# A change to a kernel

A Trainium2 kernel in raw Bass. Each change is traced through the code before it is run; then its result is given, and at the end why.

## The inputs

From the reference program:

~~~python
D_MODEL = 1024
BATCH = 1
SEQ = 512
DEPTH = 2
CHUNK = 64
MEM_LEN = 256
Q_BLOCK = 128
RMS_EPS = 1e-6
NEG_INF = -1e30
FOX_HEAD_DIM = 64
FOX_HEADS = (D_MODEL // 2) // FOX_HEAD_DIM
DIFF_QK_DIM = 64
DIFF_V_DIM = 2 * DIFF_QK_DIM
DIFF_HEADS = (D_MODEL // 2) // DIFF_V_DIM
ATTN_IN_WIDTH = 3 * FOX_HEADS * FOX_HEAD_DIM + FOX_HEADS + DIFF_HEADS * (4 * DIFF_QK_DIM + DIFF_V_DIM)
MLSTM_HEADS = 4
MLSTM_V_DIM = D_MODEL // MLSTM_HEADS
MLSTM_QK_DIM = MLSTM_V_DIM // 2
MLSTM_CONV = 4
MLSTM_IN_WIDTH = 2 * MLSTM_HEADS * MLSTM_QK_DIM + 2 * MLSTM_HEADS * MLSTM_V_DIM + 2 * MLSTM_HEADS
XATTN_HEADS = 4
XATTN_HEAD_DIM = D_MODEL // XATTN_HEADS
D_FF = 256 * math.ceil(8 * D_MODEL / 3 / 256)
FFN_CONV = 3
N_EVEN = (DEPTH + 1) // 2
N_ODD = DEPTH // 2
DEPTH_2 = 1
A_WIDTH = D_MODEL // 2
A_HEAD = 64
A_HEADS = A_WIDTH // A_HEAD
A_DECAY_RANK = 64
A_ICLR_RANK = 64
A_GATE_RANK = 128
GN_EPS = 64e-5
B_WIDTH = D_MODEL // 2
B_BLOCKS = 8
B_BLOCK = B_WIDTH // B_BLOCKS
def setup_inputs(seed=0):
    out = dict(first_inputs(seed))
    for name, value in second_inputs(seed + 1).items():
        if name != "x":
            out[name + "_2"] = value
    return out
def setup_inputs(seed=0):
    import zlib
    import numpy as np
    out = dict(_drawn_inputs(seed))
    spreads = {}
    factors = {'xattn_norm': 8.0,
     'mem_norm': 3.641,
     'diff_lk1': 4.104,
     'diff_lq2': 4.137,
     'mlstm_b_i': 62.53,
     'mlstm_head_norm': 3.059,
     'w2_2': 2.888,
     'a0_2': 3.747,
     'lnx_g_2': 8.0,
     'lnx_b_2': 18.074,
     'b_rgate_2': 26.23,
     'b_igate_2': 6.768,
     'b_rg_2': 8.49,
     'b_re_2': 10.85,
     'g_final_2': 9.606,
     'conv_b_2': 2.695,
     'g_ffn_2': 2.857,
     'b_ada_f_2': 3.122}
    for name, (base, spread) in spreads.items():
        noise = np.random.default_rng([zlib.crc32(name.encode()), seed]).standard_normal(out[name].shape)
        drawn = base * np.exp(spread * noise) if base else spread * noise
        out[name] = __import__('jax').numpy.asarray(drawn.astype(out[name].dtype))
    for name, factor in factors.items():
        out[name] = (out[name] * factor).astype(out[name].dtype)
    return out
~~~

## The kernel

This version passes the check below. Parts that the changes do not touch are left out, as marked.

~~~python
import math
from contextlib import ExitStack
import concourse.bass as bass
import numpy as np
from concourse import mybir
ACT = mybir.ActivationFunctionType
ALU = mybir.AluOpType
AX = mybir.AxisListType
F32 = mybir.dt.float32
F32R = mybir.dt.float32r
I32 = mybir.dt.int32
P = 128
T = 512
D = 1024
# ... lines 15 to 35 left out
GROUPS, PER_GROUP, EXPERTS, FE = 4, 8, 32, 256
ROWS_AHEAD = 4
CAP = HALF
MORE = 2 * T // CAP
MOE_TILES = EXPERTS + MORE
STEPS = MOE_TILES // 2
MAIN_PLACE = tuple(e + e // 2 for e in range(EXPERTS))
MORE_PLACE = tuple(3 * o + 2 for o in range(MORE))
# ... lines 44 to 71 left out
def first_loads(sp, units, skip=0):
# ... lines 73 to 78 left out
    def __init__(self, eng, sem, i=0, per=0):
        self.eng, self.sem, self.base, self.n = eng, sem, i * per, 0
# ... lines 81 to 85 left out
class Core:
    def __init__(self, nc, ctx, A, where):
        self.nc, self.A, self.where = nc, A, where
        self.signals_of = None
        def sb(name, shape, dt=F32):
            return ctx.enter_context(nc.sbuf_tensor(name, shape, dt))
# ... lines 92 to 112 left out
        slots, slots_r = zip(*(two_names(nc, ctx, f"weights{s}", [P, SLOT]) for s in range(SLOTS)))
        self.ring = WeightRing(list(slots), list(slots_r), [ctx.enter_context(nc.semaphore(f"weights_ready{s}")) for s in range(SLOTS)])
        self.bank = [ctx.enter_context(nc.psum_tensor(f"bank{b}", [P, 512], F32)) for b in range(8)]
    def flag(self, ctx, name):
# ... lines 117 to 120 left out
        self.signals.append(s.num)
# ... lines 122 to 131 left out
        sem = lambda name: self.flag(ctx, name)
        sb = lambda name, shape, dt=F32: ctx.enter_context(nc.sbuf_tensor(f"{tag}_{name}", shape, dt))
# ... lines 134 to 453 left out
def stage_dense_residual(g, units, coming, src, gate=None, columns=None, gain=None, early=True, prepare=False, moe=None):
# ... lines 455 to 457 left out
    with ExitStack() as ctx:
        sem, sb = g.stage(ctx, f"dense{units.base[0]}")
# ... lines 460 to 489 left out
        def _(sp):
            def both(i, more=()):
                for b in range(2):
                    sp.wait_ge(w_split, 2 * i + b - 1)
                    units.load(sp, i, b)
                    for s in more[2 * b:2 * b + 2]:
# ... lines 496 to 511 left out
            if moe is not None:
                for e in range(2, 4):
                    moe.load_up(sp, e)
                    moe.load_down(sp, e)
# ... lines 516 to 622 left out
UNITS = FOX_PAIRS + DIFF_HEADS
# ... lines 624 to 632 left out
def stage_attention(g, units, coming):
# ... lines 634 to 644 left out
    with ExitStack() as ctx:
        sem, sb = g.stage(ctx, "attention")
# ... lines 647 to 691 left out
        def _(pe):
# ... lines 693 to 793 left out
            for u in range(UNITS):
                more = u + 1 < UNITS
# ... lines 796 to 799 left out
                if more:
# ... lines 801 to 803 left out
                if more:
                    project(u + 1, 1)
                turn(u, 0)
                if more:
# ... lines 808 to 812 left out
        def _(act):
# ... lines 814 to 873 left out
            for u in range(UNITS):
                more = u + 1 < UNITS
# ... lines 876 to 878 left out
                if more:
# ... lines 880 to 885 left out
                if more:
# ... lines 887 to 1001 left out
def stage_cross_attention(g, units, coming, layer):
# ... lines 1003 to 1007 left out
    with ExitStack() as ctx:
        sem, sb = g.stage(ctx, f"cross{layer}")
        norm = Norm(g, ctx, g.cols(f"xattn_norm{layer}", KT), lo=two_names(nc, ctx, f"xattn{layer}_xn_lo", [P, KT, T]))
        mem_scaled, mem_rounded, mem_split = (sem(n) for n in ("mem_scaled", "mem_rounded", "mem_split"))
        w_rounded, w_split = [[sem(f"w_{what}{s}") for s in range(3)] for what in ("rounded", "split")]
# ... lines 1013 to 1271 left out
def stage_ffn_up(g, units, coming, layer, h):
# ... lines 1273 to 1275 left out
    with ExitStack() as ctx:
        sem, sb = g.stage(ctx, f"up{layer}")
        y = sb("y", [P, 4, T])
        norm = Norm(g, ctx, g.cols(f"ffn_norm{layer}", KT), lo=two_names(nc, ctx, f"up{layer}_xn_lo", [P, KT, T]), early=IN_BANK)
# ... lines 1280 to 1364 left out
def stage_mlstm(g, units, coming):
# ... lines 1366 to 1371 left out
    with ExitStack() as ctx:
        sem, sb = g.stage(ctx, "mlstm")
        norm = Norm(g, ctx, g.cols("mix_norm1", KT), lo=two_names(nc, ctx, "mlstm_xn_lo", [P, KT, T]), early=IN_BANK)
        w_rounded, w_split = [[sem(f"w_{what}{s}") for s in range(3)] for what in ("rounded", "split")]
# ... lines 1376 to 1564 left out
        def _(act):
# ... lines 1566 to 1592 left out
            def weights(i, kb):
# ... lines 1594 to 1598 left out
            def head(i, later):
# ... lines 1600 to 1611 left out
                for kb in range(2):
                    weights(i, kb)
                if later:
                    round_weights(i + 1, QK)
                for kb in range(2, TT):
                    weights(i, kb)
# ... lines 1618 to 1632 left out
        def _(pool):
            def rest(i, s, more=0):
                pool.wait_ge(w_rounded[s], i + more + 1)
# ... lines 1636 to 1746 left out
        sem, sb = g.stage(ctx, f"modulation{first}")
# ... lines 1748 to 1786 left out
        sb = lambda name, shape: ctx.enter_context(nc.sbuf_tensor(f"rec_{name}", shape, F32))
# ... lines 1788 to 1795 left out
        sb = lambda name, shape: ctx.enter_context(nc.sbuf_tensor(f"rec_{name}", shape, F32))
# ... lines 1797 to 1805 left out
        sem, sb = g.stage(ctx, "recurrent_in")
# ... lines 1807 to 1953 left out
def stage_recurrent_gates(g, rec, rw, units):
# ... lines 1955 to 1960 left out
    with ExitStack() as ctx:
        sem, sb = g.stage(ctx, "recurrent_gates")
        xc_done, xc_read, weights_scaled, low_done, low_ready, up_done, up_read = (
            sem(n) for n in ("xc_done", "xc_read", "weights_scaled", "low_done", "low_ready", "up_done", "up_read"))
# ... lines 1965 to 1983 left out
        def _(pe):
# ... lines 1985 to 1992 left out
            def up(n):
                _, _, weights, source, _, _ = ups[n]
# ... lines 1995 to 1998 left out
                nc.tensor.matmul(g.bank[RING[n % len(RING)]][:, :], weights, source, start=True, stop=True).then_inc(up_done, 1)
# ... lines 2000 to 2018 left out
            for n in range(2 * AT):
                up(n)
# ... lines 2021 to 2028 left out
            for n in range(2 * AT, 3 * AT):
                up(n)
        @block.scalar
        def _(act):
# ... lines 2033 to 2048 left out
            for n, (out, m, _, _, f, bias) in enumerate(ups):
# ... lines 2050 to 2052 left out
                act.wait_ge(up_done, n + 1)
                more = {} if bias is None else {"bias": g.col(bias, m)}
                nc.scalar.activation(out[:, m, :], g.bank[RING[n % len(RING)]][:, :], f, **more).then_inc(up_read, 1)
# ... lines 2056 to 2118 left out
def stage_rwkv_chunks(g, rec, rw):
# ... lines 2120 to 2126 left out
    with ExitStack() as ctx:
        sem, sb = g.stage(ctx, "chunks")
        S = [sb(f"S{p}", [P, PAIRS, C]) for p in TWO]
# ... lines 2130 to 2142 left out
        for p in TWO:
# ... lines 2144 to 2161 left out
            chunks.append(w)
# ... lines 2163 to 2362 left out
        sem, sb = g.stage(ctx, "merge")
# ... lines 2364 to 2551 left out
class Experts:
    UP, DOWN = 4 * 2 * FE, D
    def __init__(self, nc, ctx, g, A, rkv):
        sb = lambda name, shape, dt=F32: ctx.enter_context(nc.sbuf_tensor(f"moe_{name}", shape, dt))
        sem = lambda name: ctx.enter_context(nc.semaphore(f"moe_{name}"))
# ... lines 2557 to 2560 left out
        self.more_up, self.more_down = sb("more_up", [P, 2, MORE], I32), sb("more_down", [P, MORE], I32)
        self.more_end = sb("more_end", [P, EXPERTS])
# ... lines 2563 to 2568 left out
        slots = [*ring[0:2], *freed, ring[2], *(sb(f"weights{i}", [P, SLOT])[:, :] for i in range(3))]
        last = g.xn[:, :, :].rearrange("p k n -> p (k n)")
        ups, downs = [t[:, 0:self.UP] for t in slots], [t[:, self.UP:SLOT] for t in slots]
# ... lines 2572 to 2576 left out
        self.w_up, self.w_down = A["experts_up"], A["experts_down"]
    def gather(self, pool, n):
        pool.indirect_dma_start(out=self.gather_rows[n % ROWS_AHEAD], out_offset=None, in_=self.rows,
                                in_offset=bass.IndirectOffsetOnAxis(ap=self.token[:, n:n + 1], axis=0),
                                bounds_check=T - 1, oob_is_err=False).then_inc(self.gathered[n % ROWS_AHEAD], 16)
    def load_up(self, sp, e):
        for s in range(2):
            sp.dma_start(self.main_ups[e % 4][s], self.w_up[(2 * e + s) * P:(2 * e + s + 1) * P, :]).then_inc(self.up_ready[e % 4], 16)
    def load_down(self, sp, e):
        for j in range(2):
            sp.dma_start(self.main_downs[e % 4][j], self.w_down[e * P:(e + 1) * P, j * D:(j + 1) * D]).then_inc(self.down_ready[e % 4], 16)
def stage_router(g, moe):
    nc = g.nc
    LOGITS = GROUPS + EXPERTS
    with ExitStack() as ctx:
        sem, sb = g.stage(ctx, "router")
# ... lines 2593 to 2608 left out
        hot = sb("hot", [P, 2, TT, EXPERTS])
        both = sb("both", [P, TT, EXPERTS])
        earlier = sb("earlier", [P, P])
        more, more_start = sb("more", [P, EXPERTS]), sb("more_start", [P, EXPERTS])
        own_place, jump = sb("own_place", [P, EXPERTS]), sb("jump", [P, EXPERTS])
        limits = sb("limits", [P, T // CAP - 1])
        over, beyond_tile = sb("over", [P, EXPERTS, T // CAP - 1]), sb("beyond_tile", [P, 2 * TT, T // CAP - 1])
        picked = sb("picked", [P, 2, TT, EXPERTS])
# ... lines 2617 to 2625 left out
        def _(sp):
            for e in range(2):
                moe.load_up(sp, e)
                moe.load_down(sp, e)
# ... lines 2630 to 2634 left out
        def _(pe):
# ... lines 2636 to 2657 left out
            for t in range(TT):
                for s in range(t + 1):
                    nc.tensor.matmul(g.bank[1][:, t * EXPERTS:(t + 1) * EXPERTS], (earlier if s == t else g.ones)[:, :],
                                     both[:, s, :], start=(s == 0), stop=(s == t))
            for t in range(TT):
                mm = nc.tensor.matmul(g.bank[1][:, TT * EXPERTS:(TT + 1) * EXPERTS], g.ones[:, :], both[:, t, :],
# ... lines 2664 to 2684 left out
        def _(dve):
# ... lines 2686 to 2693 left out
            def one_hot_max(values, top, out, n):
                do(v.tensor_reduce(top, values, AX.X, ALU.max))
                do(v.tensor_tensor(out, values, last(top, n), ALU.is_ge))
                do(v.tensor_scalar(out, out, -float(n), float(n), ALU.mult, ALU.add))
                do(v.tensor_tensor(out, out, iota(n).unsqueeze(1).broadcast_to([P, TT, n]), ALU.add))
                do(v.tensor_reduce(first[:, :], out, AX.X, ALU.min))
                do(v.tensor_tensor(out, iota(n).unsqueeze(1).broadcast_to([P, TT, n]), last(first[:, :], n), ALU.is_equal))
            do(v.scalar_tensor_tensor(earlier[:, :], g.causal_T[:, :], 0.0, g.ident[:, :], ALU.is_equal, ALU.subtract))
            dve.wait_ge(logits_done, 1)
            do(v.tensor_tensor(logits[:, :, :], g.bank[0][:, 0:TT * LOGITS].rearrange("p (t n) -> p t n", n=LOGITS),
                               g.cols("b_router", LOGITS).unsqueeze(1).broadcast_to([P, TT, LOGITS]), ALU.add))
            groups = logits[:, :, 0:GROUPS]
            one_hot_max(groups, top[:, :], group[:, :, :], GROUPS)
            v.tensor_tensor(exps[:, :, :], groups, last(top[:, :], GROUPS), ALU.subtract).then_inc(to_exp, 1)
            do(v.tensor_tensor(parts[:, :, :, :], logits[:, :, GROUPS:LOGITS].rearrange("p t (g e) -> p t g e", e=PER_GROUP),
                               last(group[:, :, :], PER_GROUP), ALU.mult))
            do(v.tensor_reduce(inside[:, :, :], parts[:, :, :, :].rearrange("p t g e -> p t e g"), AX.X, ALU.add))
            one_hot_max(inside[:, :, :], best[:, 0, :], here[:, 0, :, :], PER_GROUP)
            do(v.scalar_tensor_tensor(inside[:, :, :], here[:, 0, :, :], -3e38, inside[:, :, :], ALU.mult, ALU.add))
            one_hot_max(inside[:, :, :], best[:, 1, :], here[:, 1, :, :], PER_GROUP)
            v.tensor_tensor(second[:, :], best[:, 1, :], best[:, 0, :], ALU.subtract).then_inc(to_exp, 1)
            for c in range(2):
                do(v.tensor_tensor(hot[:, c, :, :].rearrange("p t (g e) -> p t g e", e=PER_GROUP), last(group[:, :, :], PER_GROUP),
                                   here[:, c, :, :].unsqueeze(2).broadcast_to([P, TT, GROUPS, PER_GROUP]), ALU.mult))
            v.tensor_tensor(both[:, :, :], hot[:, 0, :, :], hot[:, 1, :, :], ALU.add).then_inc(chosen, 1)
            dve.wait_ge(exp_done, 2)
            do(v.tensor_reduce(total[:, :], exps[:, :, :], AX.X, ALU.add))
            do(v.scalar_tensor_tensor(total[:, :], second[:, :], 1.0, total[:, :], ALU.add, ALU.mult))
            do(v.reciprocal(moe.weight[:, 0, :], total[:, :]))
            do(v.tensor_tensor(moe.weight[:, 1, :], moe.weight[:, 0, :], second[:, :], ALU.mult))
            pick = lambda out, of: (do(v.tensor_tensor(picked[:, :, :, :], hot[:, :, :, :], of, ALU.mult)),
                                    do(v.tensor_reduce(out[:, :, :], picked[:, :, :, :], AX.X, ALU.add)))
            of_expert = lambda a: a.unsqueeze(1).unsqueeze(1).broadcast_to([P, 2, TT, EXPERTS])
            pick(expert, of_expert(g.cols("main_place", EXPERTS)))
            do(v.tensor_scalar(own_place[:, :], g.cols("main_place", EXPERTS), -1.0, -1.0, ALU.mult, ALU.add))
            do(v.tensor_scalar(limits[:, :], iota(T // CAP - 1), float(CAP), float(CAP), ALU.mult, ALU.add))
            dve.wait_ge(counted, 1)
            ranks = g.bank[1][:, 0:TT * EXPERTS].rearrange("p (t e) -> p t e", e=EXPERTS)
            counts = g.bank[1][:, TT * EXPERTS:(TT + 1) * EXPERTS]
            tiles = T // CAP - 1
            do(v.tensor_tensor(over[:, :, :], last(counts, tiles), limits[:, :].unsqueeze(1).broadcast_to([P, EXPERTS, tiles]), ALU.is_gt))
            do(v.tensor_reduce(more[:, :], over[:, :, :], AX.X, ALU.add))
            do(v.tensor_tensor_scan(moe.more_end[:, :], g.ones[:, 0:EXPERTS], more[:, :], 0.0, ALU.mult, ALU.add))
            do(v.tensor_tensor(more_start[:, :], moe.more_end[:, :], more[:, :], ALU.subtract))
            do(v.scalar_tensor_tensor(jump[:, :], more_start[:, :], 3.0, own_place[:, :], ALU.mult, ALU.add))
            pick(slot, ranks.unsqueeze(1).broadcast_to([P, 2, TT, EXPERTS]))
            pick(start, of_expert(jump[:, :]))
            flat = lambda a: a[:, :, :].rearrange("p c t -> p (c t)")
            do(v.tensor_tensor(beyond_tile[:, :, :], last(flat(slot), tiles), limits[:, :].unsqueeze(1).broadcast_to([P, 2 * TT, tiles]),
                               ALU.is_ge))
            do(v.tensor_reduce(flat(past), beyond_tile[:, :, :], AX.X, ALU.add))
            do(v.scalar_tensor_tensor(slot[:, :, :], past[:, :, :], -float(CAP), slot[:, :, :], ALU.mult, ALU.add))
            do(v.scalar_tensor_tensor(start[:, :, :], past[:, :, :], 3.0, start[:, :, :], ALU.mult, ALU.add))
            do(v.scalar_tensor_tensor(start[:, :, :], past[:, :, :], 0.0, start[:, :, :], ALU.is_gt, ALU.mult))
            do(v.tensor_tensor(expert[:, :, :], expert[:, :, :], start[:, :, :], ALU.add))
            do(v.tensor_tensor(by_slot[:, :, :], iota(CAP).unsqueeze(1).broadcast_to([P, 2 * TT, CAP]), last(flat(slot), CAP), ALU.is_equal))
            for n in range(2 * TT):
                v.tensor_scalar(by_tile[:, n, :], iota(MOE_TILES), expert[:, n // TT, n % TT:n % TT + 1], g.col("pair_number", n),
                                ALU.is_equal, ALU.mult).then_inc(placed, 1)
            dve.wait_ge(table_done, 1)
            do(v.tensor_scalar(empty[:, :], g.bank[7][:, 0:STEPS], 0.0, g.col("beyond"), ALU.is_equal, ALU.mult))
            do(v.scalar_tensor_tensor(place[:, :], g.bank[7][:, 0:STEPS], -1.0, empty[:, :], ALU.add, ALU.add))
            do(v.tensor_copy(moe.pair[:, :], place[:, :]))
            v.tensor_scalar(moe.token[:, :], moe.pair[:, :], 1, None, ALU.logical_shift_right).then_inc(token_ready, 1)
        @block.gpsimd
        def _(pool):
            pool.wait_ge(stored, 16 * TT)
            pool.wait_ge(token_ready, 1)
            for n in range(ROWS_AHEAD):
                moe.gather(nc.gpsimd, n)
def after(eng, semaphore, count):
    if not isinstance(count, int) or count > 0:
        eng.wait_ge(semaphore, count)
def stage_experts(g, moe, out_ap):
    nc = g.nc
    halves = (slice(0, HALF), slice(HALF, P))
    main_at, more_at = ({place: i for i, place in enumerate(places)} for places in (MAIN_PLACE, MORE_PLACE))
    main_step, more_step = [p // 2 for p in MAIN_PLACE], [p // 2 for p in MORE_PLACE]
    with ExitStack() as ctx:
        sem, sb = g.stage(ctx, "experts")
# ... lines 2774 to 2780 stand in the diff
        back_turned, back_read = sem("back_turned"), sem("back_read")
        down_done, out_read_act, out_read_dve = sem("down_done"), sem("out_read_act"), sem("out_read_dve")
# ... lines 2783 to 2789 stand in the diff
        diagonals, tile_turned, added = sem("diagonals"), sem("tile_turned"), sem("added")
        tile_squared, meaned, rooted, inverted, scaled, final_act, final_dve, stored, table = (
            sem(n) for n in ("tile_squared", "meaned", "rooted", "inverted", "scaled", "final_act", "final_dve", "stored", "root_table"))
        pairs = moe.pair_rows.rearrange("(t p c) n -> t p (c n)", p=P, c=2)
        pair_rows = [moe.slots[t][:, 0:2 * D] for t in range(TT)]
        diagonal = [[sb(f"diagonal{c}_{t}", [P, P])[:, :] for t in range(TT)] for c in range(2)]
        squares = [moe.slots[4 + t][:, D:2 * D] for t in range(TT)]
        roots = [moe.slots[4 + t][:, 2 * D:2 * D + P] for t in range(TT)]
        inverse = [moe.slots[4 + t][:, 2 * D + P:2 * D + 2 * P] for t in range(TT)]
        x_of = [g.x[:, :, t * P:(t + 1) * P] for t in range(TT)]
        y_of = [g.mix[:, :, t * P:(t + 1) * P] for t in range(TT)]
        silu, act_in, back = sb("silu", [P, FE]), sb("act", [P, FE]), sb("back", [P, 2, P])
# ... lines 2802 to 2812 stand in the diff
                sp.dma_start(pair_rows[t], pairs[t]).then_inc(loaded[t], 16)
            for t in range(TT):
                sp.wait_ge(final_act, t + 1)
                sp.wait_ge(final_dve, t + 1)
                sp.dma_start(out_ap[:, :, t * P:(t + 1) * P], g.mix[:, :, t * P:(t + 1) * P]).then_inc(stored, 16)
            sp.wait_ge(stored, 16 * TT)
        @block.gpsimd
# ... lines 2820 to 2830 stand in the diff
                                             bounds_check=EXPERTS * P - 1, oob_is_err=False).then_inc(more_down_ready[o % 2], 16)
            for here in more_ups:
                nc.gpsimd.memset(here, 0.0).then_inc(cleared, 1)
# ... lines 2834 to 2840 stand in the diff
                load_more_down(o)
            for n in range(STEPS):
                if n + ROWS_AHEAD < STEPS:
                    pool.wait_ge(turned, 2 * n + 2)
                    moe.gather(nc.gpsimd, n + ROWS_AHEAD)
                for o in range(MORE - 1):
                    if more_step[o] == n + 1:
                        load_more_up(o + 1)
                pool.wait_ge(out_read_act, n + 1)
                pool.wait_ge(out_read_dve, n + 1)
                nc.gpsimd.indirect_dma_start(out=moe.pair_rows, out_offset=bass.IndirectOffsetOnAxis(ap=moe.pair[:, n:n + 1], axis=0),
                                             in_=out[n % 2], in_offset=None,
                                             bounds_check=2 * T - 1, oob_is_err=False).then_inc(scattered[n % 2], 16)
                for o in range(MORE - 2):
                    if more_step[o] == n:
                        pool.wait_ge(down_done, 2 * n + 2)
                        load_more_down(o + 2)
            for b in range(2):
                pool.wait_ge(scattered[b], 16 * STEPS // 2)
        @block.tensor
        def _(pe):
            def turn(n):
                pe.wait_ge(gathered[n % ROWS_AHEAD], 16 * (n // ROWS_AHEAD) + 16)
                after(pe, turn_read_act, n)
                after(pe, turn_read_dve, n)
                for k in range(KT):
                    mm = nc.tensor.transpose(g.bank[k // 4][:, k % 4 * P:(k % 4 + 1) * P], rows[n % ROWS_AHEAD][:, k * P:(k + 1) * P],
                                             g.ident[:, :])
                    if k % 4 == 3:
                        mm.then_inc(turned, 1)
            def up(n):
                pe.wait_ge(turn_read_act, n + 1)
                pe.wait_ge(turn_read_dve, n + 1)
                weights, more = [], None
                for place in (2 * n, 2 * n + 1):
                    if place in main_at:
                        e = main_at[place]
                        pe.wait_ge(moe.up_ready[e % 4], 32 * (e // 4) + 32)
# ... lines 2879 to 2888 stand in the diff
                    if k == KT // 2 - 1:
                        mm.then_inc(up_half_done, 1)
                mm.then_inc(up_done, 1)
            def turn_back(n):
                pe.wait_ge(product_done, n + 1)
                for j in range(2):
                    mm = nc.tensor.transpose(g.bank[4][:, j * P:(j + 1) * P], act_in[:, j * P:(j + 1) * P], g.ident[:, :])
                mm.then_inc(back_turned, 1)
            def down(n):
                pe.wait_ge(back_read, n + 1)
                after(pe, out_read_act, n)
                after(pe, out_read_dve, n)
                weights = []
                for place in (2 * n, 2 * n + 1):
                    if place in main_at:
                        e = main_at[place]
                        pe.wait_ge(moe.down_ready[e % 4], 32 * (e // 4) + 32)
                        weights.append(moe.main_downs[e % 4])
                    else:
                        o = more_at[place]
                        pe.wait_ge(more_down_ready[o % 2], 16 * (o // 2) + 16)
                        weights.append([moe.more_downs[o % 2][:, j * D:(j + 1) * D] for j in range(2)])
                for h in range(2):
                    for j in range(2):
                        for half, w in zip(halves, weights):
                            mm = nc.tensor.matmul(g.bank[5 + h][half, :], back[:, j, half], w[j][:, h * T:(h + 1) * T],
                                                  start=(j == 0), stop=(j == 1))
                    mm.then_inc(down_done, 1)
            turn(0)
            up(0)
            turn(1)
            for n in range(STEPS):
                turn_back(n)
                if n + 1 < STEPS:
                    up(n + 1)
                if n + 2 < STEPS:
                    turn(n + 2)
                down(n)
            def turn_tile(t):
                pe.wait_ge(loaded[t], 16)
                if t == 0:
                    pe.wait_ge(diagonals, 2 * TT)
                for h in range(2):
                    after(pe, added, 2 * (t - 2) + h + 1 if t >= 2 else 0)
                    for j in range(4):
                        k = 4 * h + j
                        for c in range(2):
                            mm = nc.tensor.matmul(g.bank[2 * (t % 2) + h][:, j * P:(j + 1) * P],
                                                  pair_rows[t][:, c * D + k * P:c * D + (k + 1) * P], diagonal[c][t],
                                                  start=(c == 0), stop=(c == 1))
                    mm.then_inc(tile_turned, 1)
            def mean(t):
                pe.wait_ge(tile_squared, t + 1)
                for k in range(KT):
                    mm = nc.tensor.matmul(g.bank[4 + t][:, 0:P], g.mean_all[:, :], squares[t][:, k * P:(k + 1) * P],
                                          start=(k == 0), stop=(k == KT - 1))
                mm.then_inc(meaned, 1)
            turn_tile(0)
            for t in range(TT):
                if t + 1 < TT:
                    turn_tile(t + 1)
                mean(t)
        @block.scalar
        def _(act):
            def read_turned(n):
                act.wait_ge(turned, 2 * n + 1)
                after(act, up_done, n - 1)
                nc.scalar.activation(xt[n % 2][:, 0:4, :].rearrange("p k n -> p (k n)"), g.bank[0][:, :], ACT.Copy).then_inc(turn_read_act, 1)
            def read_up(n):
                act.wait_ge(up_done, n + 1)
                after(act, product_done, n)
                nc.scalar.activation(silu[:, :], g.bank[2 + n % 2][:, 0:FE], ACT.Silu).then_inc(silu_done, 1)
            read_turned(0)
            read_turned(1)
            read_up(0)
            for n in range(STEPS):
                if n + 2 < STEPS:
                    read_turned(n + 2)
                if n + 1 < STEPS:
                    read_up(n + 1)
                act.wait_ge(down_done, 2 * n + 1)
# ... lines 2970 to 2995 left out
        def _(dve):
            def read_turned(n):
                dve.wait_ge(turned, 2 * n + 2)
                after(dve, up_done, n - 1)
# ... lines 3000 to 3004 left out
            def load_rows():
# ... lines 3006 to 3011 left out
                do(v.tensor_tensor(ended, moe.more_end[:, :].unsqueeze(1).broadcast_to([P, MORE, EXPERTS]),
                                   numbers.unsqueeze(2).broadcast_to([P, MORE, EXPERTS]), ALU.is_le))
                do(v.tensor_reduce(which, ended, AX.X, ALU.add))
                for out, rows_each, first_row in ((moe.more_up[:, 0, :], 2 * P, 0), (moe.more_up[:, 1, :], 2 * P, P), (moe.more_down[:, :], P, 0)):
# ... lines 3016 to 3023 left out
            for n in range(STEPS):
                dve.wait_ge(back_turned, n + 1)
                after(dve, down_done, 2 * n)
# ... lines 3027 to 3031 left out
                dve.wait_ge(down_done, 2 * n + 2)
# ... lines 3033 to 3078 left out
def lay_out(v):
# ... lines 3080 to 3083 left out
    for l in range(2):
        for n in ("mix", "xattn", "mem", "ffn"):
            table.append((f"{n}_norm{l}", as_columns(v[f"{n}_norm"][l])))
        table.append((f"ffn_conv{l}", as_columns(np.concatenate([v["ffn_conv_w"][l].reshape(-1), v["ffn_conv_b"][l]]))))
    w = v["attn_w_in"][0]
    table.append(("w_forget", by_partition(w[:, 1536:1544])))
    table.append(("fox_bf", padded_column(v["attn_fox_bf"][0])))
    table.append(("diff_l", np.concatenate([padded_column(v[n][0]) for n in ("diff_lq1", "diff_lk1", "diff_lq2", "diff_lk2")], 1)))
    table.append(("subln", as_columns(v["diff_subln"][0])))
# ... lines 3093 to 3095 left out
    for l in range(2):
# ... lines 3097 to 3099 left out
        up = v["ffn_w_up"][l]
        cut = [side(up[:, P * u:P * u + P], up[:, FF + P * u:FF + P * u + P]) for u in range(FT)]
        a[f"w_up{l}"] = units_of([cut[n:n + 2] for n in range(0, FT, 2)])
# ... lines 3103 to 3110 left out
def lay_out_mlstm(v, a, table):
    w = v["mlstm_w_in"][0]
    table.append(("w_gates", by_partition(w[:, 2048:2056])))
    table.append(("mlstm_b", padded_column(np.concatenate([v["mlstm_b_i"][0], v["mlstm_b_f"][0]]))))
    table.append(("conv_qk", as_columns(v["mlstm_conv_qk"][0])))
    table.append(("head_norm", as_columns(v["mlstm_head_norm"][0])))
# ... lines 3117 to 3120 left out
def lay_out_second(v, a, table):
    for name in ("mu_rkv", "w0", "a0", "k_k", "k_a", "lnx_g", "lnx_b", "conv_b", "b_rgate", "b_igate", "lam",
                 "g_mix", "g_ffn", "mu_wag", "r_k"):
        table.append((name, as_columns(v[f"{name}_2"][0])))
    table.append(("final_norm", as_columns(v["final_norm"])))
    table.append(("g_final", as_columns(v["g_final_2"])))
    a["c_row"] = np.broadcast_to(v["c_2"].reshape(1, D), (P, D))
    table.append(("b_ada", np.concatenate([as_columns(v["b_ada_2"][0]), as_columns(v["b_ada_f_2"])], 1)))
    table.append(("conv_w", as_columns(v["conv_w_2"][0])))
    s, t = np.arange(CHUNK)[:, None], np.arange(CHUNK)[None, :]
    twice = lambda m: np.concatenate([m, m], 0).astype(np.float32)
    table.append(("eye", twice(s == t)))
    table.append(("tri", np.concatenate([twice(s < t), twice(s <= t)], 1)))
    table.append(("levels", np.concatenate([twice((s >> l + 1 == t >> l + 1) & (t >> l & 1 == 1) & (s >> l & 1 == 0))
# ... lines 3135 to 3151 left out
def lay_out_experts(v, a, table):
    table.append(("w_router", by_partition(side(v["w_rg_2"][0], v["w_re_2"][0]))))
    bias = np.concatenate([v["b_rg_2"][0], v["b_re_2"][0]])
    table.append(("b_router", np.broadcast_to(bias, (P, bias.size))))
    p = np.arange(P, dtype=np.float32)[:, None]
    table.append(("iota", np.broadcast_to(np.arange(P, dtype=np.float32), (P, P))))
    table.append(("pair_number", np.concatenate([2 * (P * t + p) + c + 1 for c in range(2) for t in range(TT)], 1)))
    table.append(("beyond", 8 * T + 2 * p))
    table.append(("main_place", np.broadcast_to(np.array(MAIN_PLACE, np.float32), (P, EXPERTS))))
    table.append(("partition", p))
    last_row = [np.where(p == 0, n * EXPERTS * P - 1.0, 1e6) for n in (1, 2)]
    table.append(("last_row", np.concatenate(last_row, 1).astype(np.float32)))
    up = [side(v["w1e_2"][0][e], v["w3e_2"][0][e]) for e in range(EXPERTS)]
    a["experts_up"] = np.concatenate([by_partition(up[e][s * T:(s + 1) * T]) for e in range(EXPERTS) for s in range(2)], 0)
    a["experts_down"] = np.concatenate([by_partition(v["w2e_2"][0][e]) for e in range(EXPERTS)], 0)
# ... lines 3167 to 3170 left out
def build(nc, A, where, out):
    with ExitStack() as ctx:
# ... lines 3173 to 3177 left out
        for layer in range(2):
# ... lines 3179 to 3182 left out
            stage_dense_residual(g, U[f"w_xattn_out{layer}"], U[f"w_up{layer}"], g.mix, prepare=True)
            with nc.sbuf_tensor(f"hidden{layer}", [P, FT, T], F32) as hidden:
                stage_ffn_up(g, U[f"w_up{layer}"], U[f"w_down{layer}"], layer, hidden)
# ... lines 3186 to 3213 left out
~~~

## The check

Each version is built for the chip and then run in the instruction-level simulator with its race detector on. The run must end, and the outputs must be finite and agree with the reference within bounds. A version can fail by a data race, a semaphore race, a deadlock, NaN or inf, wrong values, a read of memory that it has not written, or a refusal by the build. The simulator fills memory that was never written with NaN and refuses most reads of bytes that still belong to an earlier tile. The race detector takes semaphore waits and drains, with what follows from them, as order. Queue order serves between TensorE's matmuls and transposes, except in the row-tile case below; on another engine it does not order a compute instruction's write after an earlier compute instruction's read, whatever the distance. It also counts as data races, when nothing orders them, two engines on one PSUM bank and 32-partition quadrant, reads included; two matmuls from different row tiles of one tiling mode into one bank and quadrant; and two Pool instructions in which different Q7 cores both read or both write the same 16 partitions, the cores being counted from each operand's start partition. A wait on an engine's compute instruction covers its earlier compute instructions. Most reads of SBUF or PSUM bytes last written under another tensor's name are refused, padding included.

## Change 1, to the kernel above

~~~diff
--- before.py
+++ after.py
@@ -2774,7 +2774,7 @@
         cleared, passed = sem("cleared"), sem("passed")
         gathered, scattered = moe.gathered, [sem(f"scattered{b}") for b in range(2)]
         rows_step, more_rows = sem("rows_step"), sem("more_rows")
-        more_up_ready, more_down_ready = ([sem(f"more_{what}_ready{i}") for i in range(2)] for what in ("up", "down"))
+        more_up_ready, more_down_ready = ([sem(f"more_{what}_ready{i}") for i in range(n)] for what, n in (("up", 3), ("down", 2)))
         up_half_done = sem("up_half_done")
         turned, turn_read_act, turn_read_dve = sem("turned"), sem("turn_read_act"), sem("turn_read_dve")
         up_done, silu_done, product_done = sem("up_done"), sem("silu_done"), sem("product_done")
@@ -2783,7 +2783,7 @@
         rows = moe.gather_rows
         ended = g.memn[:, 0:2, :].rearrange("p a (o e) -> p (a o) e", e=EXPERTS)
         which, row = g.memn[:, 2, 0:MORE], g.memn[:, 2, MORE:2 * MORE]
-        more_ups = [sb(f"more_up{s}", [P, moe.UP])[:, :] for s in range(2)]
+        more_ups = [sb(f"more_up{s}", [P, moe.UP])[:, :] for s in range(3)]
         xt = [g.mix[:, 4 + 2 * i:6 + 2 * i, :].rearrange("p a (k n) -> p (a k) n", n=P) for i in range(2)]
         out = [g.memn[:, 4 * b:4 * b + 4, :].rearrange("p a n -> p (a n)") for b in range(2)]
         loaded = [sem(f"loaded{t}") for t in range(TT)]
@@ -2802,11 +2802,15 @@
         block = ctx.enter_context(nc.Block())
         @block.sync
         def _(sp):
-            for e in range(4, EXPERTS):
-                sp.wait_ge(up_done, main_step[e - 4] + 1)
-                moe.load_up(sp, e)
-                sp.wait_ge(down_done, 2 * main_step[e - 4] + 2)
-                moe.load_down(sp, e)
+            for n in range(main_step[EXPERTS - 5] + 2):
+                for e in range(4, EXPERTS):
+                    if main_step[e - 4] == n:
+                        sp.wait_ge(up_done, n + 1)
+                        moe.load_up(sp, e)
+                for e in range(4, EXPERTS):
+                    if main_step[e - 4] == n - 1:
+                        sp.wait_ge(down_done, 2 * (n - 1) + 2)
+                        moe.load_down(sp, e)
             for b in range(2):
                 sp.wait_ge(scattered[b], 16 * STEPS // 2)
             for t in range(TT):
@@ -2820,11 +2824,13 @@
         def _(pool):
             def load_more_up(o):
                 for s in range(2):
-                    if o > 0:
-                        pool.wait_ge((up_half_done, up_done)[s], more_step[o - 1] + 1)
-                    nc.gpsimd.indirect_dma_start(out=more_ups[s], out_offset=None, in_=moe.w_up,
+                    if s == 0 and o > 1:
+                        pool.wait_ge(up_done, more_step[o - 2] + 1)
+                    if s == 1 and o > 0:
+                        pool.wait_ge(up_half_done, more_step[o - 1] + 1)
+                    nc.gpsimd.indirect_dma_start(out=more_ups[(2 * o + s) % 3], out_offset=None, in_=moe.w_up,
                                                  in_offset=bass.IndirectOffsetOnAxis(ap=moe.more_up[:, s, o:o + 1], axis=0),
-                                                 bounds_check=2 * EXPERTS * P - 1, oob_is_err=False).then_inc(more_up_ready[s], 16)
+                                                 bounds_check=2 * EXPERTS * P - 1, oob_is_err=False).then_inc(more_up_ready[(2 * o + s) % 3], 16)
             def load_more_down(o):
                 nc.gpsimd.indirect_dma_start(out=moe.more_downs[o % 2], out_offset=None, in_=moe.w_down,
                                              in_offset=bass.IndirectOffsetOnAxis(ap=moe.more_down[:, o:o + 1], axis=0),
@@ -2834,7 +2840,7 @@
             for c in range(2):
                 for t in range(TT):
                     nc.gpsimd.tensor_scalar(diagonal[c][t], g.ident[:, :], moe.weight[:, c, t:t + 1], None, ALU.mult).then_inc(diagonals, 1)
-            pool.wait_ge(cleared, 2)
+            pool.wait_ge(cleared, len(more_ups))
             pool.wait_ge(more_rows, 3)
             load_more_up(0)
             for o in range(2):
@@ -2879,10 +2885,11 @@
                         weights.append(moe.main_ups[e % 4])
                     else:
                         more = more_at[place]
-                        weights.append(more_ups)
+                        weights.append([more_ups[(2 * more + s) % 3] for s in range(2)])
                 for k in range(KT):
                     if k % 4 == 0 and more is not None:
-                        pe.wait_ge(more_up_ready[k // 4], 16 * more + 16)
+                        q = 2 * more + k // 4
+                        pe.wait_ge(more_up_ready[q % 3], 16 * (q // 3) + 16)
                     for half, w in zip(halves, weights):
                         mm = nc.tensor.matmul(g.bank[2 + n % 2][half, :], xt[n % 2][:, k, half],
                                               w[k // 4][:, k % 4 * 2 * FE:(k % 4 + 1) * 2 * FE], start=(k == 0), stop=(k == KT - 1))
~~~

### Trace

**Step 1. Hunks in order.**
- H1: `more_up_ready` goes from two semaphores to three; `more_down_ready` stays at two.
- H2: `more_ups` goes from two SBUF tensors `[P, moe.UP]` to three.
- H3: the SP loop goes from expert order to step order, touching `main_ups`, `main_downs`, `up_ready`, `down_ready`, `up_done`, `down_done`.
- H4: `load_more_up` gets slot and semaphore `(2 * o + s) % 3` and new guards.
- H5: `cleared` is awaited at `len(more_ups)`.
- H6: PE takes its extra weights from slot `(2 * more + s) % 3` and waits at `16 * (q // 3) + 16`.

**Step 2. Constants.** `CAP=HALF` is 64, taken from `slice(HALF, P)` with two equal halves. So `MORE` is 16, `MOE_TILES` is 48, `STEPS` is 24. `MAIN_PLACE` is 0,1,3,4,6,7,9,10,..., giving `main_step` 0,0,1,2,3,3,4,5,6,6,.... `MORE_PLACE` is 2,5,8,11,...,47, giving `more_step` 1,2,4,5,7,8,...,22,23. No step holds two extra places, so the single `more` variable in `up(n)` suffices.

**Step 3. H1.** The generator yields a list of three and a list of two, unpacked into two names. Inside the inner comprehension `n` is bound by the outer generator, and `what` too. The stage gains one semaphore; those visible here number about forty, with a dozen more in `Experts`.

**Step 4. H2, space.** `UP` is 4·2·256 = 2048 floats, 8 KiB per partition, so the stage grows by 8192 bytes. Does it fit? The known pieces are x, mix and xn at 16 KiB each, memn at 8, the ring and three own slots, and now 24 KiB for `more_ups`. The widths of `SLOT`, the freed rkv storage, `more_downs`, `gather_rows` and the constant table stand in lines left out. The total cannot be formed, so a refusal for space remains as residual risk.

**Step 5. H3, coverage.** `main_step[27]` is 40//2 = 20, so `n` runs 0 to 21.
- n=0: `up_done` 1, `load_up` of 4 and 5; no down, since no step is -1.
- n=1: `up_done` 2, up of 6; then `down_done` 2, down of 4 and 5.
- n=2: `up_done` 3, up of 7; `down_done` 4, down of 6.
- n=10: `main_step` 10 belongs to e-4=14 (place 21), so up of 18 after `up_done` 11; then step 9 (e-4=12,13) gives down of 16 and 17 after `down_done` 20.
- n=20: e-4=27, up of 31 after `up_done` 21; step 19 belongs to e-4=26 (place 39), down of 30.
- n=21: no up; down of 31 after `down_done` 42.

Every expert 4..31 is loaded once each way, and in increasing order within each `e % 4`.

**Step 6. H3, overwrite and counts.** `load_up(e)` overwrites the buffer read by `up(main_step[e-4])`, whose last matmul brings `up_done` to exactly the awaited value. `down(m)` increments `down_done` twice, so 2m+2 covers both h passes over `main_downs`. PE awaits `32 * (e // 4) + 32` before reading, and the next pair on that semaphore is issued only after that reader finished. Neither a data race nor a shared count arises.

**Step 7. H3, can SP and PE block each other?** PE order is `turn_back(n)`, `up(n+1)`, `turn(n+2)`, `down(n)`. SP at n awaits `up(n)`, then `down(n-1)`, which follows `up(n)` on PE: the same order. Each expert's place is six past that of e-4, hence three steps later. `up(n)` needs loads issued at SP trip n-3, and `down(n-1)` needs downs issued at trip n-3 too, both already past. The SP order cannot stall.

**Step 8. H4, slots.** Let q = 2o+s; its slot previously held q-3. For s=0, q-3 = 2(o-2)+1, the second half of o-2, read at k=4..7 of `up(more_step[o-2])`; the guard is `up_done` at `more_step[o - 2] + 1`. For s=1, q-3 = 2(o-1), the first half of o-1, read at k=0..3; the guard is `up_half_done` at `more_step[o - 1] + 1`, raised at `k == KT // 2 - 1` after both halves.
- o=0: slots 0 and 1, no guard.
- o=1: slot 2, unguarded since o>1 is false, and never used before; slot 0 after `up_half_done` 2, that is up(1).
- o=2: slot 1 after `up_done` 2; slot 2 after `up_half_done` 3, that is up(2).
- o=15: q=30, slot 0, previous q=27 (o=13), `up_done` at 41//2+1 = 21; q=31, slot 1, previous q=28 (o=14), `up_half_done` 23.

PSUM writes and matmuls complete in program order by the Trainium skill's TensorE page, so the half-way increment does cover every earlier read of that half.

**Step 9. H4, does Pool hang?** At Pool trip n = `more_step[o]`-1, `load_more_up(o+1)` awaits at most `up_half_done` n+2, the first half of `up(n+1)`. PE reaches that before `down(n)`, needing row gather n+1 (issued at least three trips before, or in the router), the loads of o issued earlier, SP's `load_up` for the step's main place (step 7), and reads by ACT and DVE. `up(n+1)` does not need the scatter of step n. The old guards asked for `up_done` n+2 at the same point, so the new ones are weaker. The loop loads o=1..15, the last at n=21. No cycle.

**Step 10. H6, semaphores.** For place 2, q=0 and 1: sem 0 at 16, sem 1 at 16. For o=1, q=2, 3: sem 2 at 16, sem 0 at 32. For o=15, q=30, 31: sem 0 at 176, sem 1 at 176; sem 0 received q=0,3,...,30, eleven increments, 176. Could q+3 increment the semaphore before PE's wait for q? Its guard needs matmuls issued after that wait, so one DMA at a time is in flight per semaphore, as the DMA page asks. The k=4 wait uses q=2·more+1, matching `w[1]`.

**Step 11. H5 and first reads.** The loop `for here in more_ups` clears three tensors, each raising `cleared`, and Pool awaits 3 before any gather. An out-of-range row skips its write; slot 2 then still holds zeros under its own name, and later stale finite weights only reach unused tiles, as with two buffers. The memset takes a plain SBUF operand, legal on GpSimd. Whether unseen lines also touch `cleared` is not shown; the old count of two matched the two memsets.

**Step 12. Tail.** The pair loads into `moe.slots` still follow both `scattered` waits, which follow the last `out_read_*` and thus `down(23)` and all `up` matmuls. The memory that the third tensor takes from earlier stages depends on the stage's block boundary, left out.

**Step 13. Weighing.** No fault was met. The riskiest new access is the gather of q into slot q%3 while PE may still read q-3; `pool.wait_ge(up_half_done, more_step[o - 1] + 1)` and `pool.wait_ge(up_done, more_step[o - 2] + 1)` close it. A remaining doubt is the extra 8 KiB per partition. The forecast is a pass.

Verdict before the run: it passes the check (chance of passing: 85 in 100).

### Result

The version passed the check. It also gave the right result on a Trainium2 chip.

## Why change 1 passed

A near version failed with a data race:

~~~text
RaceCondition: Single-core race (core 0)
WRITE(experts_more_up2) without proper synchronization with prior op WRITE(experts_more_up2) which is Pool instruction #398, but this WRITE is only synchronized with Pool instructions through #397. The current op is SDMA packets on SWDGE queue 0 (qPoolDynamic) engines 0,1,2,3,4,5,6,7,8,9,10,11,12,13,14,15 (#9 on engine 0).
Prior Instruction I-14768 :  PL Memset out=[dt.float32@experts_more_up2_set:[[2048, 128], [1, 2048]]] mode=Const constant=0  update:S[cleared]++1
[cut]
~~~

From that version to this one:

~~~diff
--- before.py
+++ after.py
@@ -2775,5 +2775,5 @@
         gathered, scattered = moe.gathered, [sem(f"scattered{b}") for b in range(2)]
         rows_step, more_rows = sem("rows_step"), sem("more_rows")
-        more_up_ready, more_down_ready = ([sem(f"more_{what}_ready{i}") for i in range(2)] for what in ("up", "down"))
+        more_up_ready, more_down_ready = ([sem(f"more_{what}_ready{i}") for i in range(n)] for what, n in (("up", 3), ("down", 2)))
         up_half_done = sem("up_half_done")
         turned, turn_read_act, turn_read_dve = sem("turned"), sem("turn_read_act"), sem("turn_read_dve")
@@ -2831,5 +2831,5 @@
                     nc.gpsimd.indirect_dma_start(out=more_ups[(2 * o + s) % 3], out_offset=None, in_=moe.w_up,
                                                  in_offset=bass.IndirectOffsetOnAxis(ap=moe.more_up[:, s, o:o + 1], axis=0),
-                                                 bounds_check=2 * EXPERTS * P - 1, oob_is_err=False).then_inc(more_up_ready[s], 16)
+                                                 bounds_check=2 * EXPERTS * P - 1, oob_is_err=False).then_inc(more_up_ready[(2 * o + s) % 3], 16)
             def load_more_down(o):
                 nc.gpsimd.indirect_dma_start(out=moe.more_downs[o % 2], out_offset=None, in_=moe.w_down,
@@ -2841,5 +2841,5 @@
                 for t in range(TT):
                     nc.gpsimd.tensor_scalar(diagonal[c][t], g.ident[:, :], moe.weight[:, c, t:t + 1], None, ALU.mult).then_inc(diagonals, 1)
-            pool.wait_ge(cleared, 2)
+            pool.wait_ge(cleared, len(more_ups))
             pool.wait_ge(more_rows, 3)
             load_more_up(0)
@@ -2889,5 +2889,6 @@
                 for k in range(KT):
                     if k % 4 == 0 and more is not None:
-                        pe.wait_ge(more_up_ready[k // 4], 16 * more + 16)
+                        q = 2 * more + k // 4
+                        pe.wait_ge(more_up_ready[q % 3], 16 * (q // 3) + 16)
                     for half, w in zip(halves, weights):
                         mm = nc.tensor.matmul(g.bank[2 + n % 2][half, :], xt[n % 2][:, k, half],
~~~

The place where the change could most easily break is the first gather into the new third slot. For q = 2 (o = 1, s = 0), `load_more_up` has no guard, because `o > 1` is false. The only earlier writer of that slot is its memset, and the last wait on Pool that covers it is `pool.wait_ge(cleared, len(more_ups))`, now 3.

The near version kept `pool.wait_ge(cleared, 2)`. Its message names the pair: a SWDGE write to `experts_more_up2` against the Pool Memset I-14768, Pool instruction #398, with order only through #397. A count of two covers the first two memsets; the third is #398. The message does not print which gather it was; likely q = 2.

The deciding rule comes from the message: a compute instruction issued earlier on Pool is not by that alone ordered before a DMA that Pool issues later; a wait or an explicit drain must cover it.

Later reuse is closed by code. Slot q % 3 last held q − 3, whose reads end at `up_half_done` for s = 1 and `up_done` for s = 0. PE's `16 * (q // 3) + 16` counts that slot's own gathers.

The trace in hindsight. The forecast was right. Step 11 decided the spot the near version shows: three tensors each raise `cleared` and Pool awaits 3. Steps 8 and 10 close slot reuse and counts; q = 30 and q = 31 both recount to 176, and the guards 21 and 23 hold. 

The pass settles the space doubt of step 4 and the stage-boundary doubt of step 12 for the third tensor. Steps 2, 4, 11 and 12 leaned on left-out lines: the value of `HALF`, the slot widths, other uses of `cleared`, the out-of-range rows and the block boundary. Step 13 ranked the later reuse as riskiest; the near run broke against the memset of slot 2, likely at the slot's first fill.

To carry over. When a buffer that is cleared and then filled by Pool-issued DMA gains a slot, check that the wait on the clearing semaphore counts the new clear, above all where the slot's first fill has no other guard.
